# A change to a kernel

A Trainium2 kernel in raw Bass. Each change is traced through the code before it is run; then its result is given, and at the end why.

## The inputs

From the reference program:

~~~python
D_MODEL = 1024
BATCH = 1
SEQ = 512
DEPTH = 1
DEC_BATCH = 8
DEC_SEQ = 4
PAST_LEN = 2048
PAGE_SIZE = 128
HEAD_DIM = 64
NSA_HEADS = 8
NSA_KV_HEADS = 2
NSA_REP = NSA_HEADS // NSA_KV_HEADS
CMP_STRIDE = 16
CMP_BLOCK = 2 * CMP_STRIDE
CMP_HIDDEN = 2 * HEAD_DIM
SEL_BLOCK = 64
SEL_TOPN = 16
NSA_WINDOW = 512
NSA_QBLOCK = 64
DIL_HEADS = 4
DIL_CONFIGS = ((128, 1), (512, 4), (2048, 16))
N_DIL = 3
DIL_QBLOCK = 128
ROPE_THETA = 500000.0
ROPE_DIM = HEAD_DIM // 4
N_GROUPS = 4
EXPERTS_PER_GROUP = 8
N_EXPERTS = N_GROUPS * EXPERTS_PER_GROUP
EXPERT_TOPK = 2
EXPERT_FF = 256
MOE_BLOCK = 128
RMS_EPS = 1e-6
NSA_Q_DIM = NSA_HEADS * HEAD_DIM
NSA_KV_DIM = NSA_KV_HEADS * HEAD_DIM
DIL_DIM = DIL_HEADS * HEAD_DIM
SPLIT_POINTS = (NSA_Q_DIM,
                NSA_Q_DIM + 6 * NSA_KV_DIM,
                NSA_Q_DIM + 6 * NSA_KV_DIM + 3 * NSA_HEADS,
                NSA_Q_DIM + 6 * NSA_KV_DIM + 3 * NSA_HEADS + 3 * N_DIL * DIL_DIM)
~~~

The reference program's inputs, by name, type and shape:

~~~text
x_prompt: float32 [1, 512, 1024]
x_sample: float32 [8, 4, 1024]
cache_nsa_paged: float32 [1, 160, 128, 4, 2, 64]
cache_nsa_win: float32 [1, 8, 512, 2, 2, 64]
cache_dil_w128: float32 [1, 8, 128, 2, 4, 64]
cache_dil_w512: float32 [1, 8, 512, 2, 4, 64]
cache_dil_w2048: float32 [1, 8, 2048, 2, 4, 64]
page_table: int32 [8, 16]
norm_mix: float32 [1, 1024]
w_in: float32 [1, 1024, 5656]
cmp_pe_k: float32 [1, 32, 64]
cmp_w1_k: float32 [1, 2048, 128]
cmp_w2_k: float32 [1, 128, 64]
cmp_pe_v: float32 [1, 32, 64]
cmp_w1_v: float32 [1, 2048, 128]
cmp_w2_v: float32 [1, 128, 64]
w_branch_nsa: float32 [1, 512, 1024]
w_branch_dil: float32 [1, 256, 1024]
w_out: float32 [1, 1024, 1024]
norm_ffn: float32 [1, 1024]
router_grp_w: float32 [1, 1024, 4]
router_grp_b: float32 [1, 4]
router_exp_w: float32 [1, 1024, 32]
router_exp_b: float32 [1, 32]
expert_w_up: float32 [1, 32, 1024, 512]
expert_w_down: float32 [1, 32, 256, 1024]
norm_final: float32 [1024]
~~~

## The kernel

This version passes the check below. Parts that the changes do not touch are left out, as marked.

~~~python
import concourse.bass as bass
from concourse import mybir
from contextlib import ExitStack
import numpy as np
F32, I32, BF16 = mybir.dt.float32, mybir.dt.int32, mybir.dt.bfloat16
ALU, ACT, AX = mybir.AluOpType, mybir.ActivationFunctionType, mybir.AxisListType
P = 128
D = 1024
KD = D // P
TP, BS, SS = 512, 8, 4
TS = BS * SS
T = TP + TS
NT = TP // P
ROWS = [P] * NT + [TS]
# ... lines 15 to 36 left out
MAXOVER = (2 * T - 1) // BLK
# ... lines 38 to 62 left out
MERGE_RING = 3
class Link:
    def __init__(self, eng, sem, base=None):
        self.eng, self.sem, self.base, self.n = eng, sem, base, 0
    def __call__(self, ins):
        self.n += 1
        ins.then_inc(self.sem, 1)
        if self.base is None:
# ... lines 71 to 86 left out
class Program:
# ... lines 88 to 97 left out
    def ps(self, ctx, name, shape):
        return ctx.enter_context(self.nc.psum_tensor(name, shape, F32))
# ... lines 100 to 107 left out
            def _(sp):
                sp.nop()
# ... lines 110 to 112 left out
    def credit(self):
        with self.nc.Block() as block:
            @block.sync
            def _(sp):
                for s in self.uncredited:
# ... lines 118 to 129 stand in the diff
            s_ev = self.sem(f"{tag}_hT_written")
            s_rms = self.sem(f"{tag}_rms_ready")
            s_dve = self.sem(f"{tag}_dve_chain")
            s_st = self.sem(f"{tag}_h_stored")
            with nc.Block() as block:
                @block.sync
                def _(sp):
                    if on_sync is not None:
                        on_sync(sp)
                    if h_store is not None:
                        for t in range(NT + 1):
                            sp.wait_ge(s_h, t + 1)
                            sp.dma_start(h_store[t * P:t * P + ROWS[t], :], h[:ROWS[t], t, :]).then_inc(s_st, 16)
                        sp.wait_ge(s_st, 16 * (NT + 1))
                @block.scalar
                def _(act):
                    for t in range(NT + 1):
                        if s_x is not None:
# ... lines 148 to 153 left out
                        act.activation(ms[:ROWS[t], t:t + 1], ms[:ROWS[t], t:t + 1], ACT.Sqrt,
                                       bias=self.eps[:ROWS[t], :], scale=1.0 / D).then_inc(s_rms, 1)
                    if split is not None:
                        for t in range(NT + 1):
                            for half in range(2):
                                act.wait_ge(s_tp, 2 * t + half + 1)
                                act.copy(split[1](t)[:, 4 * half:4 * half + 4, :],
                                         tp[:, 2 * (t % 2) + half, :, :ROWS[t]]).then_inc(s_ev, 1)
                @block.gpsimd
                def _(pool):
                    if on_pool is not None:
                        on_pool(pool)
                def evacuate(dve, link, t):
                    n = ROWS[t]
                    if split is not None:
                        rest, whole = split
# ... lines 170 to 175 left out
                        dve.wait_ge(s_tp, 2 * t + half + 1)
                        dve.tensor_copy(hT[:, 4 * half:4 * half + 4, t * P:t * P + n],
                                        tp[:, 2 * (t % 2) + half, :, :n]).then_inc(s_ev, 1)
# ... lines 179 to 186 stand in the diff
                        dve.wait_ge(s_rms, t + 1)
                        inv = ms[:n, NT + 1 + t:NT + 2 + t]
                        link(dve.reciprocal(inv, ms[:n, t:t + 1]))
                        dve.scalar_tensor_tensor(h[:n, t, :], xt[:n, t, :], inv, gain[:n, :],
                                                 ALU.mult, ALU.mult).then_inc(s_h, 1)
# ... lines 192 to 203 stand in the diff
                        if t >= 2:
                            pe.wait_ge(s_ev, 2 * t - 2)
                        for k in range(KD):
                            ins = pe.transpose(tp[:, 2 * (t % 2) + k // 4, k % 4, :n],
                                               h[:n, t, k * P:(k + 1) * P], self.ident[:n, :n])
                            if k % 4 == 3:
                                ins.then_inc(s_tp, 1)
    def project(self, hT, hT_rest, w, wu, wr, s_w, rows, src, tables_loaded):
# ... lines 212 to 215 left out
        with ExitStack() as s:
# ... lines 217 to 223 left out
            self.s_mw = [self.sem(f"merge_w_loaded{j}") for j in range(MERGE_RING)]
            self.credit()
            with nc.Block() as block:
                @block.sync
                def _(sp):
# ... lines 229 to 236 left out
                    for m in range(MERGE_RING):
# ... lines 238 to 275 left out
                def _(act):
                    with act.Fori(0, TURNS) as i:
                        for u in range(2):
                            copies(act, 0, act.copy, s_act, u, i)
                    copies(act, 0, act.copy, s_act, 0, TURNS)
                @block.vector
                def _(dve):
                    def split(u, k):
                        dve.wait_ge(s_w[u], 16 * k + 16 + CREDIT)
                        upper_part(dve, wu[:, u], w[:, u]).then_inc(s_up, 1)
                        dve.wait_ge(s_up, 2 * k + u + 1 + CREDIT)
                        rest_part(dve, wr[:, u], w[:, u], wu[:, u]).then_inc(s_sp, 1)
                    split(0, 0)
                    with dve.Fori(0, TURNS) as i:
                        split(1, i)
                        copies(dve, 1, dve.tensor_copy, s_dve, 0, i)
                        split(0, i + 1)
                        copies(dve, 1, dve.tensor_copy, s_dve, 1, i)
                    copies(dve, 1, dve.tensor_copy, s_dve, 0, TURNS)
    def load_merge_w(self, sp, m):
        c = C_MRG + m * P
        sp.dma_start(self.merge_w[:, m % MERGE_RING], self.i["w_in"][0][:, c:c + P].rearrange("(k p) c -> p k c", p=P)
                     ).then_inc(self.s_mw[m % MERGE_RING], 16)
    def finish_rows(self, rows, qrot, src, kcT, vc, hT, hT_rest, sg):
# ... lines 300 to 302 left out
        with ExitStack() as s:
# ... lines 304 to 306 left out
            kp = self.ps(s, "pc_kp", [P, 512])
            b = self.compress_buffers(s, "pc", n, tp, hp, kp, self.lsem("pc_transposed"),
# ... lines 309 to 314 left out
            s_mu = self.sem("merge_w_upper_ready")
            s_ms = self.sem("merge_w_split")
            s_mm = self.sem("merge_half_summed")
# ... lines 318 to 323 stand in the diff
                def _(sp):
                    def next_merge_w(ms):
                        for m in ms:
                            sp.wait_ge(s_mm, 2 * (m - MERGE_RING) + 2)
# ... lines 328 to 359 left out
                def _(pe):
                    def merge_gate(m):
                        pe.wait_ge(s_ms, m + 1)
                        q = m % MERGE_RING
                        for half in range(2):
# ... lines 365 to 367 left out
                            tok = slice(half * HT, (half + 1) * HT)
                            for c in range(KD):
                                ins = product_of_parts(pe, mg[n % 3][:, 0:HT],
# ... lines 371 to 377 stand in the diff
                        merge_gate(m)
                @block.scalar
                def _(act):
# ... lines 381 to 389 left out
                    for t in range(NT + 1):
                        act.copy(qrot[:ROWS[t], t, :], rows[:ROWS[t], t, 0:QD]).then_inc(s_qc, 1)
                    for t in range(NT + 1):
# ... lines 393 to 398 stand in the diff
                    for j in range(2):
                        act.wait_ge(s_mst[j], 16 * KD)
                def rotate(eng, which, n, t, r):
# ... lines 402 to 420 left out
                def _(dve):
                    def split_merge_w(m):
                        q = m % MERGE_RING
                        dve.wait_ge(self.s_mw[q], 16 * (m // MERGE_RING) + 16)
                        if m >= MERGE_RING:
                            dve.wait_ge(s_mm, 2 * (m - MERGE_RING) + 2)
                        upper_part(dve, self.merge_w_upper[:, q], self.merge_w[:, q]).then_inc(s_mu, 1)
                        dve.wait_ge(s_mu, m + 1)
                        rest_part(dve, self.merge_w_rest[:, q], self.merge_w[:, q], self.merge_w_upper[:, q]).then_inc(s_ms, 1)
# ... lines 430 to 432 left out
                    def between_copies(kg):
                        if kg == 0:
                            rotate_dil(0)
                        else:
                            split_merge_w(kg + 2)
# ... lines 438 to 445 stand in the diff
                        rotate_dil(t)
                        split_merge_w(2 * t + 4)
                        split_merge_w(2 * t + 5)
                    for m in range(14, 2 * KD):
                        split_merge_w(m)
                @block.gpsimd
                def _(pool):
                    for t in range(NT + 1):
                        m = ROWS[t]
                        rotate(pool, 0, 2 * t, t, rows[:m, t, C_KS:C_KS + 4 * KVD].rearrange(
                            "p (a x h d) -> p a x h d", a=2, x=2, d=HD)[:, :, 0])
                        pool.wait_ge(s_qc, t + 1 + CREDIT)
                        pool.nop(nofuse=True)
                        rotate(pool, 0, 2 * t + 1, t, qrot[:m, t, :].rearrange("p (a h d) -> p a h d", a=1, d=HD))
# ... lines 460 to 468 left out
    def first_loads(self, rows, gain, w):
# ... lines 470 to 473 left out
        s_id, s_gain, s_eps = self.sem("identity_loaded"), self.sem("gain_loaded"), self.sem("eps_and_zeros_ready")
        s_cmp, s_m, s_c = self.sem("cmp_w_loaded"), self.sem("masks_loaded"), self.sem("tables_loaded")
        s_cast = self.sem("masks_cast")
        self.s_pages = self.sem("page_table_loaded")
        self.credit()
# ... lines 479 to 492 stand in the diff
                dve.memset(self.w2k[:, :, :], 0.0).then_inc(s_eps, 1)
        def load_tables(sp):
# ... lines 495 to 499 left out
                sp.dma_start(self.page_rows[c:P:8, 0, :], self.i["page_table"].rearrange("b p -> p b"),
                             allow_slow_non_contiguous=True).then_inc(self.s_pages, 16)
# ... lines 502 to 515 stand in the diff
                    ins = pe.matmul(bp[:, 64 + kv:65 + kv], self.w1[:, kv, j, :], self.peT[:, kv, j:j + 1],
                                    start=j == 0, stop=j == 15)
            ins.then_inc(s_bp, 1)
        def pe_copied(dve, bp):
            dve.wait_ge(s_bp, 1)
            dve.tensor_copy(self.peT[:, :, :], bp[:, 0:32].rearrange("p (a j) -> p a j", a=2)).then_inc(s_bd, 1)
        def bias_copied(dve, bp):
# ... lines 523 to 532 stand in the diff
        return self.ks[:parts, a:a + n]
    def r(self, name):
        a, n = R_AT[name]
# ... lines 536 to 539 left out
    def compress_buffers(self, s, tag, n, tp, hp, kp, s_tp, s_ev, tp_per=8, ev_per=4):
        b = dict(n=n, tp=tp, hp=hp, kp=kp, s_tp=s_tp, s_ev=s_ev, tp_per=tp_per, ev_per=ev_per)
# ... lines 542 to 548 left out
    def compress_pe(self, pe, b, src, call, src_ready, beside=None):
        n = b["n"]
        e0 = b["ev_per"] * call + b["ev_per"] - 4
        def transposes(kg):
            src_ready(kg)
            for half in range(2):
                pe.wait_ge(b["s_ev"][half], e0 + kg + CREDIT)
                for jj in range(4):
                    ins = pe.transpose(b["tp"][half][:, jj * n:(jj + 1) * n], src(kg, 4 * half + jj),
                                       self.ident[:n, :n])
                ins.then_inc(b["s_tp"], 1)
        def hidden(kg):
# ... lines 561 to 563 left out
            for j in range(16):
                ins = pe.matmul(b["hp"][kg % 2][:, 0:n - 1], self.w1[:, kg // 2, j, :],
# ... lines 566 to 568 left out
        for kg in range(4):
            if kg < 3:
                transposes(kg + 1)
            if beside is not None:
                beside(kg)
            hidden(kg)
        if beside is not None:
            beside(4)
        pe.wait_ge(b["s_g"], 4 * call + 4 + CREDIT)
        pe.wait_ge(b["s_out"], 2 * call + CREDIT)
        for g in range(2):
            pe.matmul(b["kp"][:, 0:n - 1], self.w2k[:, g, :], b["hid"][:, g, 0:n - 1], start=g == 0, stop=g == 1)
        for g in range(2):
            ins = pe.matmul(b["kp"][0:n - 1, P + g * HD:P + (g + 1) * HD], b["hid"][:, 2 + g, 0:n - 1],
# ... lines 583 to 593 left out
    def compress_act(self, act, b, call, beside=None):
# ... lines 595 to 602 left out
        for kg in range(4):
            if kg < 3:
                self.compress_copies(act, act.copy, b, 1, kg + 1, call)
            if beside is not None:
                beside(kg)
            gelu(kg)
    def compress_dve(self, dve, b, call, kT, v, beside=None):
        n = b["n"]
        for kg in range(4):
            self.compress_copies(dve, dve.tensor_copy, b, 0, kg, call)
            if beside is not None:
                beside(kg)
        dve.wait_ge(b["s_kv"], call + 1 + CREDIT)
        dve.tensor_copy(kT, b["kp"][:, 0:n - 1]).then_inc(b["s_out"], 1)
        dve.tensor_copy(v, b["kp"][0:n - 1, P:2 * P]).then_inc(b["s_out"], 1)
    def prompt_nsa(self, rows, qrot, kcT, vc, o_tok):
# ... lines 619 to 621 left out
        with ExitStack() as s:
# ... lines 623 to 664 left out
            with nc.Block() as block:
                @block.tensor
                def _(pe):
                    for j, c in enumerate((C_KS, C_KW)):
                        for t in range(NT):
                            ins = pe.transpose(PT[j][:, t * P:(t + 1) * P], rows[:, t, c:c + KVD], self.ident[:, :])
# ... lines 671 to 674 left out
                    with pe.Fori(0, REP) as r:
# ... lines 676 to 678 left out
                        for j in range(2):
                            for t in range(NT):
                                ins = pe.transpose(PT[j][:, t * P:(t + 1) * P], stq[:, j, t, :], self.ident[:, :])
# ... lines 682 to 700 left out
                        def trans(u):
                            g, i = divmod(u, NT)
                            pe.wait_ge(s_ex, U * r + u + 1 + CREDIT)
                            for j, copied in enumerate((s_pd, s_pa)):
                                pe.wait_ge(copied, U * r + u + CREDIT)
                                for kb in range(i + 1):
                                    ins = pe.transpose(PT[j][:, kb * P:(kb + 1) * P],
                                                       ex[:, u % 2, j, kb * P:(kb + 1) * P], self.ident[:, :])
                                ins.then_inc(s_t, 1)
                        def pv(u):
# ... lines 711 to 714 left out
                            for j, (c, copied) in enumerate(((C_VS, s_pd), (C_VW, s_pa))):
# ... lines 716 to 729 left out
                        for g in range(KVH):
                            ins = pe.transpose(CT[:, g, :],
                                               cx[:, g * NT:(g + 1) * NT, :].rearrange("p u c -> p (u c)"), self.ident[:, :])
# ... lines 733 to 740 left out
                def _(sp):
                    sp.dma_start(self.ks[:, :], self.c["sample"]).then_inc(s_ks, 16)
                    sp.wait_ge(s_z, 1 + CREDIT)
                    for i in range(NT):
                        sp.dma_start(vcz[32 * i:32 * i + NC, i, :], vc[:, :]).then_inc(s_vz, 16)
                    with sp.Fori(0, REP) as r:
                        sp.wait_ge(s_qt, 2 * r + 2 + CREDIT)
                        for j in range(BS // REP):
                            self.move_cache(sp, "cache_dil_w2048", "dil2048_sample", BS // REP * r + j)
                    sp.wait_ge(s_ks, 16 + CREDIT)
                @block.gpsimd
                def _(pool):
                    pool.memset(vcz[:, :, :], 0.0).then_inc(s_z, 1)
                    pool.memset(cx[:, :, :], 0.0).then_inc(s_z, 1)
                    pool.memset(qT[:, :, :, :], 0.0).then_inc(s_z, 1)
                    with pool.Fori(0, REP) as r:
                        pool.wait_ge(s_qt, 2 * r + CREDIT)
                        pool.nop(nofuse=True)
                        for j, src in ((1, qrot), (0, rows)):
                            q = src[:, 0:NT, 0:QD].rearrange("p t (g x) -> p t g x", g=KVH)[:, :, :, bass.ds(r * HD, HD)]
                            pool.tensor_copy(stq[:, j].rearrange("p t (g d) -> p t g d", g=KVH), q).then_inc(s_st, 1)
# ... lines 762 to 855 left out
    def prompt_dilated(self, rows, o_tok):
# ... lines 857 to 859 left out
        with ExitStack() as s:
# ... lines 861 to 887 left out
            with nc.Block() as block:
                @block.sync
                def _(sp):
                    with sp.Fori(0, 2) as jp:
                        sp.wait_ge(s_qt, 6 * jp + 6 + CREDIT)
                        for j in range(BS // 2):
                            for src, dst in (("cache_dil_w512", "dil512_sample"), ("cache_dil_w128", "dil128_sample"),
                                             ("cache_nsa_win", "nsa_win_sample")):
                                self.move_cache(sp, src, dst, BS // 2 * jp + j)
                    sp.wait_ge(self.s_rows_out, 16 * self.n_rows_out)
                @block.gpsimd
                def _(pool):
                    pool.memset(qT[:, :, :, :], 0.0).then_inc(s_z, 1)
                    with pool.Fori(0, 2) as jp:
                        pool.wait_ge(s_qt, 6 * jp + CREDIT)
                        pool.nop(nofuse=True)
                        for g in range(3):
                            for qk in range(2):
                                c = col_q(g) + qk * DD
                                pool.tensor_copy(stq[:, qk, g], rows[:, 0:NT, bass.ds(c + jp * P, P)]).then_inc(s_st, 1)
                @block.tensor
                def _(pe):
                    pe.wait_ge(s_z, 1 + CREDIT)
                    with pe.Fori(0, 2) as jp:
                        pe.wait_ge(s_pc[0], 2 * U * jp + CREDIT)
                        pe.wait_ge(s_pc[1], U * jp + CREDIT)
                        for m in range(6):
# ... lines 915 to 918 left out
                            for t in range(NT):
                                ins = pe.transpose(PT[:, m % 2, t * P:(t + 1) * P], stq[:, qk, g, t, :], self.ident[:, :])
# ... lines 921 to 936 left out
                        def trans(u):
                            hh, i = divmod(u, NT)
                            pe.wait_ge(s_ex, U * jp + u + 1 + CREDIT)
                            for g in (1, 2, 0):
# ... lines 941 to 947 left out
                                for a in range(len(blocks(i, g))):
                                    ins = pe.transpose(out[:, a * P:(a + 1) * P], ex[:, u % 2, g, a * P:(a + 1) * P],
                                                       self.ident[:, :])
                                ins.then_inc(s_t, 1)
                        def pv(u):
# ... lines 953 to 956 left out
                            for g in (1, 2, 0):
                                kb = blocks(i, g)
                                c = col_q(g) + 2 * DD
                                for a, b in enumerate(kb):
# ... lines 961 to 1045 left out
    def prompt_outputs_transposed(self, o_tok, oT):
# ... lines 1047 to 1049 left out
        with ExitStack() as s:
# ... lines 1051 to 1053 left out
            with nc.Block() as block:
                @block.tensor
                def _(pe):
                    for c in range(C):
                        if c >= 2:
                            pe.wait_ge(s_ev, c - 1)
                        for t in range(NT):
                            ins = pe.transpose(tp[:, c % 2, t * P:(t + 1) * P], o_tok[:, t, c * P:(c + 1) * P], self.ident[:, :])
                        ins.then_inc(s_tp, 1)
                @block.vector
                def _(dve):
                    dve.wait_ge(self.s_pages, 8 * 16)
                    dve.tensor_scalar(ix[:, 1, :], ix[:, 0, :], float(PAGE // STRIDE), self.k("chunk_in_page"),
                                      ALU.mult, ALU.add).then_inc(s_ix, 1)
                    for c in range(C):
                        dve.wait_ge(s_tp, c + 1)
                        dve.tensor_copy(oT[:, c, 0:TP], tp[:, c % 2, :]).then_inc(s_ev, 1)
    def sample_queries(self, rows, qrot):
# ... lines 1072 to 1074 left out
        with ExitStack() as s:
# ... lines 1076 to 1087 left out
            jobs = [(tl, j, kind, src) for tl in range(2) for j, (kind, src) in enumerate(srcs)]
            turned = [n for n, job in enumerate(jobs) if job[2] != "gate"]
            def turns_before(n):
                return sum(m < n for m in turned)
            with nc.Block() as block:
                @block.tensor
                def _(pe):
                    cols = [C_KS, C_KW] + [col_q(g) + DD + ch * P for g in range(3) for ch in range(2)]
                    for j, c in enumerate(cols):
                        ins = pe.transpose(nk[:, j, :], rows[:TS, t, c:c + P], self.ident[:TS, :TS])
                    ins.then_inc(s_nk, 1)
                    for n in range(len(jobs) + 2):
# ... lines 1100 to 1105 left out
                        if n - 2 in turned:
# ... lines 1107 to 1111 left out
                            for ch in range(1 if kind == "nsa" else 2):
                                ins = pe.transpose(tr[before % 2][:, ch * P:(ch + 1) * P],
                                                   (red[:, m % 4, :] if kind == "nsa" else row[:, m % 4, ch * P:(ch + 1) * P]),
                                                   self.ident[:, :])
                            ins.then_inc(s_tr, 1)
                @block.scalar
                def _(act):
                    for m in turned:
                        tl, j, kind, _ = jobs[m]
                        before = turns_before(m)
                        act.wait_ge(s_tr, before + 1)
                        if kind == "nsa":
                            act.copy(self.qT_nsa[:, tl, j, :], tr[before % 2][:, 0:P]).then_inc(s_cp, 1)
                        else:
                            act.copy(self.qT_dil[:, tl, 2 * (j - 2):2 * (j - 2) + 2, :],
                                     tr[before % 2][:, 0:2 * P].rearrange("p (a r) -> p a r", a=2)).then_inc(s_cp, 1)
# ... lines 1128 to 1155 left out
                def _(pool):
                    pool.tensor_copy(self.vnew[:, 0:KVD], rows[:TS, t, C_VS:C_VS + KVD]).then_inc(s_vn, 1)
                    pool.tensor_copy(self.vnew[:, KVD:2 * KVD], rows[:TS, t, C_VW:C_VW + KVD]).then_inc(s_vn, 1)
                    for g in range(3):
                        c = col_q(g) + 2 * DD
                        pool.tensor_copy(self.vnew[:, 2 * KVD + g * DD:2 * KVD + (g + 1) * DD],
                                         rows[:TS, t, c:c + DD]).then_inc(s_vn, 1)
    def sample_dilated(self, oT):
# ... lines 1164 to 1167 left out
        with ExitStack() as s:
# ... lines 1169 to 1215 left out
            with nc.Block() as block:
                @block.sync
                def _(sp):
                    with sp.Fori(0, 2) as i:
                        for b in range(4):
                            n = i * 4 + b
                            sp.wait_ge(s_pv[b], i + CREDIT)
                            sp.nop(nofuse=True)
                            sp.dma_start(kv12[:, b, 0], caches[1][bass.ds(n, 1)].rearrange("o (c j) x -> c (o j) x", j=4)).then_inc(s_l1[b], 16)
                            sp.dma_start(kv12[:, b, 1], caches[2][bass.ds(n, 1)].rearrange("o (c j) x -> c (o j) x", j=16)[:, 0:SS, :]).then_inc(s_ld[b], 16)
                            sp.dma_start(kvw[:, b], win[bass.ds(n, 1)].rearrange("o (c j) x -> c (o j) x", j=4)).then_inc(s_ld[b], 16)
                            sp.dma_start(kv0[:, b], caches[0][bass.ds(n, 1)].rearrange("o c x -> c (o x)")).then_inc(s_ld[b], 16)
                @block.tensor
                def _(pe):
                    with pe.Fori(0, 2) as i:
# ... lines 1231 to 1279 left out
                        pe.transpose(tq[0:TS, 3 * P:4 * P], ew[:, 512:544], self.ident[:, :]).then_inc(s_tp2, 1)
# ... lines 1281 to 1314 left out
                def _(act):
                    with act.Fori(0, 2) as i:
                        copies(act, act.copy, 1, i)
                        act.wait_ge(s_nm, i + 1 + CREDIT)
                        act.activation(e[:, :], e[:, :], ACT.Exp, bias=st[:, 2:3], scale=SCALE, accum_out=st[:, 4:5])
                        act.activation(ew[:, :], ew[:, :], ACT.Exp, bias=st[:, 3:4], scale=SCALE,
                                       accum_out=st[:, 5:6]).then_inc(s_ex, 1)
                        act.wait_ge(s_tp2, 3 * i + 2 + CREDIT)
                        act.copy(pTw[:, :], tp[1][:, :]).then_inc(s_pt, 1)
                        act.wait_ge(s_tp2, 3 * i + 3 + CREDIT)
                        act.copy(pTn[:, :, :], tq[0:TS, :].rearrange("p (a r) -> p a r", a=4)).then_inc(s_pt, 1)
# ... lines 1326 to 1368 left out
    def sample_nsa(self, oT):
# ... lines 1370 to 1375 left out
        with ExitStack() as s:
# ... lines 1377 to 1396 left out
            kp = self.ps(s, "sn_kp", [P, 512])
# ... lines 1398 to 1427 left out
            with nc.Block() as block:
# ... lines 1429 to 1457 left out
                def _(pe):
                    with pe.Fori(0, 2) as i:
# ... lines 1460 to 1489 left out
                        for q in (4, 0, 1, 2, 3):
# ... lines 1491 to 1494 left out
                            if q == 4:
                                pe.transpose(tp[0][0:N1, 0:P], C[:, :], self.ident[:, :]).then_inc(s_t, 1)
# ... lines 1497 to 1502 left out
                        pe.transpose(mc[0:TS, 0:P], S[:, PAST:KEYS], self.ident[:, :]).then_inc(s_t, 1)
# ... lines 1504 to 1589 left out
                        link(dve.tensor_tensor(big[:, 1, :], big[:, 1, :], k("before"), ALU.mult))
# ... lines 1591 to 1635 left out
    def mix(self, oT, x2, gain, places, wu, wd):
# ... lines 1637 to 1640 left out
        with ExitStack() as s:
# ... lines 1642 to 1654 left out
            s_gain = self.sem("ffn_gain_loaded")
# ... lines 1656 to 1660 left out
            with nc.Block() as block:
                @block.sync
                def _(sp):
# ... lines 1664 to 1675 left out
                    sp.dma_start(gain[:, :], self.i["norm_ffn"][0].partition_broadcast(P)).then_inc(s_gain, 16)
# ... lines 1677 to 1679 left out
                    sp.dma_start(bias[:, 0:NG], self.i["router_grp_b"][0].partition_broadcast(P)).then_inc(self.s_router, 16)
                    sp.dma_start(bias[:, NG:NG + NE], self.i["router_exp_b"][0].partition_broadcast(P)).then_inc(self.s_router, 16)
# ... lines 1682 to 1689 left out
                def _(pe):
                    for m in range(KD):
                        if m % HK == 0:
                            pe.wait_ge(s_w[m // HK], 32)
                        for p, (c0, n) in enumerate(products):
# ... lines 1695 to 1715 left out
                def _(pool):
                    pool.memset(self.no_token[:, :], NOBODY).then_inc(s_z, 1)
# ... lines 1718 to 1738 left out
            return s_gain
    def route(self, h2T, wt, dest, blk, turns):
# ... lines 1741 to 1744 left out
        with ExitStack() as s:
# ... lines 1746 to 1761 left out
            sq = sb("before", [P, NE, NE])
# ... lines 1763 to 1783 left out
            with nc.Block() as block:
                @block.tensor
                def _(pe):
                    pe.wait_ge(self.s_router, 80)
                    for t in range(NTT):
                        for k in range(KD):
                            ins = pe.matmul(ps[:, t, :], h2T[:, k, t * P:(t + 1) * P], wr[:, k, :], start=k == 0, stop=k == KD - 1)
                    ins.then_inc(s_l, 1)
                    pe.wait_ge(s_oh, 1)
                    for t in range(NTT + 1):
                        for u in range(min(t, NTT)):
                            ins = pe.matmul(pp[:, t, :], r("ones"), both[:, u, :], start=u == 0, stop=t == NTT and u == NTT - 1)
                        if t < NTT:
                            ins = pe.matmul(pp[:, t, :], r("earlier"), both[:, t, :], start=t == 0, stop=True)
                    ins.then_inc(s_pp, 1)
                @block.scalar
                def _(act):
                    act.wait_ge(s_sub, 1)
                    act.activation(gx[:, :, :], gx[:, :, :], ACT.Exp).then_inc(s_e, 1)
                    act.wait_ge(s_sub, 2)
                    act.activation(sc[:, 5, :], sc[:, 5, :], ACT.Exp).then_inc(s_e, 1)
                @block.vector
                def _(dve):
# ... lines 1807 to 1844 left out
                    for j in range(2, -(-T // BLK)):
# ... lines 1846 to 1868 left out
                def _(pool):
                    pool.wait_ge(s_ds, 2)
                    pool.wait_ge(self.s_zs, 16)
                    for t in range(NT + 1):
                        for j in range(2):
                            pool.indirect_dma_start(self.tok_d, bass.IndirectOffsetOnAxis(ap=dest[:ROWS[t], j, t:t + 1], axis=0),
                                                    self.token_ids[:ROWS[t], t, j, :], None).then_inc(self.s_sc, 16)
    def experts(self, wu, wd, blk, turns):
# ... lines 1877 to 1879 left out
        with ExitStack() as s:
            ix = self.sb(s, "ex_tokens", [P, 2, 2], I32)
            iy = self.sb(s, "ex_places", [P, 2, 2], I32)
            hg = self.sb(s, "ex_h", [P, 2, D])
# ... lines 1884 to 1887 left out
            ys = self.sb(s, "ex_y", [P, 2, D])
# ... lines 1889 to 1909 left out
            with nc.Block() as block:
# ... lines 1911 to 1935 left out
                def _(pool):
                    def gather(q, k):
# ... lines 1938 to 1942 left out
                        pool.indirect_dma_start(hg[:, q, :], None, self.h2_d,
                                                bass.IndirectOffsetOnAxis(ap=ix[:, q, 0:1], axis=0),
                                                bounds_check=T - 1, oob_is_err=False).then_inc(s_hg[q], 16)
                    def scatter(q, k):
# ... lines 1947 to 1955 left out
                        pool.indirect_dma_start(self.y_d, bass.IndirectOffsetOnAxis(ap=iy[:, q, 1:2], axis=0), ys[:, q, :], None,
                                                bounds_check=2 * T - 1, oob_is_err=False).then_inc(s_y[q], 16)
# ... lines 1958 to 1976 left out
                def _(pe):
                    def turn_h(q, k):
                        pe.wait_ge(s_hg[q], 16 * k + 16)
                        for half in range(2):
                            pe.wait_ge((s_hd, s_ha)[half], 2 * k + q + CREDIT)
                            pe.nop(nofuse=True)
                            for c in range(4 * half, 4 * half + 4):
                                ins = pe.transpose(tp[:, half, (c % 4) * P:(c % 4 + 1) * P], hg[:, q, c:D:KD], self.ident[:, :])
                            ins.then_inc((s_t0, s_th[q])[half], 1)
                    def up_proj(q, k):
# ... lines 1987 to 1989 left out
                        for c in range(KD):
                            for u, r in enumerate(sides):
                                ins = pe.matmul(up_ps[r, q, :], hT[:, q, c, r], wu[:, q, u, c, :], start=c == 0, stop=c == KD - 1)
                        ins.then_inc(s_up[q], 1)
                    def turn_act(q, k):
# ... lines 1995 to 1997 left out
                        for c in range(2):
                            ins = pe.transpose(tq[:, c * P:(c + 1) * P], ac[:, q, c:FF:2], self.ident[:, :])
                        ins.then_inc(s_ta, 1)
                    def down_proj(q, k):
# ... lines 2002 to 2005 left out
                        for half in range(2):
                            for c in range(2):
                                for u, r in enumerate(sides):
# ... lines 2009 to 2057 left out
                def _(dve):
# ... lines 2059 to 2064 left out
                    def copy_y(q, k):
                        dve.wait_ge(s_dn[q], k + 1 + CREDIT)
                        dve.wait_ge(s_y[q], 16 * k + 16)
                        dve.tensor_copy(ys[:, q, 512:D], dn_ps[:, 1, :]).then_inc(s_yd, 1)
# ... lines 2069 to 2081 left out
    def finish(self, x2, wt):
# ... lines 2083 to 2085 left out
        with ExitStack() as s:
            yg = self.sb(s, "fi_y", [P, NT + 1, 2, D])
            gain = self.sb(s, "fi_gain", [P, D])
            sq = self.sb(s, "fi_sq", [P, D])
# ... lines 2090 to 2094 left out
            with nc.Block() as block:
                @block.vector
                def _(dve):
                    link = Link(dve, s_d)
                    def norm(t):
# ... lines 2100 to 2102 left out
                        dve.scalar_tensor_tensor(x2[:n, t, :], x2[:n, t, :], ms[:n, 1, t:t + 1], gain[:n, :],
# ... lines 2104 to 2119 left out
                def _(act):
                    for t in range(NT + 1):
                        n = ROWS[t]
                        act.wait_ge(s_x, t + 1)
                        act.activation(sq[:n, :], x2[:n, t, :], ACT.Square, accum_out=ms[:n, 0, t:t + 1]).then_inc(s_sq, 1)
                        act.wait_ge(s_sq, t + 1)
                        act.activation(ms[:n, 0, t:t + 1], ms[:n, 0, t:t + 1], ACT.Sqrt, bias=self.eps[:n, :],
                                       scale=1.0 / D).then_inc(s_r, 1)
                @block.sync
                def _(sp):
                    for t in range(NT + 1):
                        sp.dma_start(yg[:ROWS[t], t, :, :], self.y_d[2 * t * P:2 * (t * P + ROWS[t]), :].rearrange("(r j) f -> r j f", j=2)
                                     ).then_inc(s_y[t], 16)
                    sp.dma_start(gain[:, :], self.i["norm_final"].partition_broadcast(P)).then_inc(s_g, 16)
                    for t in range(NT + 1):
                        sp.wait_ge(s_o, t + 1)
                        sp.dma_start(y_out[t], x2[:ROWS[t], t, :]).then_inc(s_st, 16)
                    sp.wait_ge(s_st, 16 * (NT + 1))
                    sp.wait_ge(self.s_moved, 16 * self.n_moved)
def shape_constants():
# ... lines 2140 to 2159 left out
    return {"route": route_constants(), "sample": sample_constants(), "cos_sin": cs, "masks": masks, "ident": np.eye(P, dtype=np.float32)}
# ... lines 2161 to 2197 left out
def route_constants():
# ... lines 2199 to 2205 left out
    put("is_token", r + P * np.arange(NT + 1)[None] < T)
# ... lines 2207 to 2216 left out
def decoder_layer(nc, ins, consts, outs):
    with ExitStack() as ctx:
        p = Program(nc, ins, consts, outs, ctx)
        p.merge_d = nc.dram_tensor("merge_gates_scratch", (2 * KD, P, T), F32).ap()
        p.h2_d = nc.dram_tensor("h2_scratch", (T, D), F32).ap()
        p.y_d = nc.dram_tensor("y_scratch", (2 * T, D), F32).ap()
# ... lines 2223 to 2227 left out
        p.ident = p.sb(ctx, "ident", [P, P])
        p.eps = p.sb(ctx, "eps", [P, 1])
        p.merge_w_rest = p.parts_place("merge_w_rest", [P, MERGE_RING, KD, P])
        p.merge_w = p.place_at("merge_w", [P, MERGE_RING, KD, P])
        oT = p.sb(ctx, "oT", [P, (QD + DD) // P, T])
        sample = ctx.enter_context(ExitStack())
        hT_rest = p.parts_place("hT_rest", [P, KD, T])
# ... lines 2235 to 2247 left out
        p.w1 = p.sb(sample, "cmp_w1", [P, 2, 16, P])
# ... lines 2249 to 2253 left out
        p.qT_dil = p.sb(dilated, "qT_dil", [P, 2, 6, P])
# ... lines 2255 to 2258 left out
        rows = p.sb(rows_life, "rows", [P, NT + 1, C_MRG])
# ... lines 2260 to 2263 left out
        p.merge_w_upper = p.parts_place("merge_w_upper", [P, MERGE_RING, KD, P], skip=4 * QR)
# ... lines 2265 to 2268 left out
        vc = p.sb(rows_life, "prompt_vc", [NCH_P - 1, KVD])
        with ExitStack() as source:
            pc_src = p.sb(source, "prompt_cmp_source", [NCH_P, 4, STRIDE, HD])
# ... lines 2272 to 2278 stand in the diff
                split = (hT_rest, lambda t: rows[:, t, 0:KD * ROWS[t]].rearrange("p (k r) -> p k r", k=KD))
                p.norm_transpose("mix", rows[:, :, 0:D], rows[:, :, D:2 * D], rows[:, 2, 2 * D:3 * D], gain,
                                 s_x, s_gain, hT, split=split, **beside)
                p.project(hT, hT_rest, w, w_upper, w_rest, s_w, rows, pc_src, tables_loaded)
            staged = p.qT_dil[:, :, :, :].rearrange("p t a r -> p (t a r)")[:, 0:2 * T].rearrange("p (j t) -> p j t", j=2)
# ... lines 2284 to 2295 left out
        x2 = p.sb(ctx, "x2", [P, NT + 1, D])
# ... lines 2297 to 2303 left out
        wd = p.sb(ctx, "ex_w_down", [P, 2, 2, 2, D])
        with ExitStack() as s:
# ... lines 2306 to 2309 left out
            gain = p.sb(s, "gain_ffn", [P, D])
            s_gain = p.mix(oT, x2, gain, mixing, wu, wd)
            h2T = p.sb(s, "h2T", [P, KD, (NT + 1) * P])
            h2 = p.sb(s, "h2", [P, NT + 1, D])
            squares = p.sb(s, "ffn_squares", [P, D])
            p.norm_transpose("ffn", x2, h2, squares, gain, None, s_gain, h2T, h_store=p.h2_d,
                             on_pool=lambda pool: pool.memset(h2T[:, :, T:(NT + 1) * P], 0.0))
# ... lines 2317 to 2319 left out
OUTS = [
    ("y_prompt", (1, TP, D)), ("y_sample", (BS, SS, D)),
# ... lines 2322 to 2327 left out
INS = ["x_prompt", "x_sample", "cache_nsa_paged", "cache_nsa_win", "cache_dil_w128", "cache_dil_w512",
       "cache_dil_w2048", "page_table", "norm_mix", "w_in", "cmp_pe_k", "cmp_w1_k", "cmp_w2_k", "cmp_pe_v",
# ... lines 2330 to 2349 left out
~~~

## The check

Each version is built for the chip and then run in the instruction-level simulator with its race detector on. The run must end, and the outputs must be finite and agree with the reference within bounds. A version can fail by a data race, a semaphore race, a deadlock, NaN or inf, wrong values, a read of memory that it has not written, or a refusal by the build. The simulator fills memory that was never written with NaN and refuses most reads of bytes that still belong to an earlier tile. The race detector takes semaphore waits and drains, with what follows from them, as order. Queue order serves between TensorE's matmuls and transposes, except in the row-tile case below; on another engine it does not order a compute instruction's write after an earlier compute instruction's read, whatever the distance. It also counts as data races, when nothing orders them, two engines on one PSUM bank and 32-partition quadrant, reads included; two matmuls from different row tiles of one tiling mode into one bank and quadrant; and two Pool instructions in which different Q7 cores both read or both write the same 16 partitions, the cores being counted from each operand's start partition. A wait on an engine's compute instruction covers its earlier compute instructions. Most reads of SBUF or PSUM bytes last written under another tensor's name are refused, padding included.

## Change 1, to the kernel above

~~~diff
--- before.py
+++ after.py
@@ -118,12 +118,11 @@
                     sp.sem_inc(s, CREDIT)
         self.uncredited = []
     def norm_transpose(self, tag, xt, h, sq, gain, s_x, s_gain, hT, h_store=None, on_sync=None, on_pool=None,
-                       beside_pe=None, beside_dve=None, split=None):
+                       s_ident=None, split=None):
         nc = self.nc
         with ExitStack() as s:
             ms = self.sb(s, f"{tag}_ms", [P, 2 * (NT + 1)])
             tp = self.ps(s, f"{tag}_tp", [P, 4, 4, P])
-            bp = self.ps(s, f"{tag}_beside_ps", [P, 512]) if beside_pe else None
             s_sq = self.sem(f"{tag}_squares_summed")
             s_h = self.sem(f"{tag}_h_ready")
             s_tp = self.sem(f"{tag}_transposed")
@@ -179,8 +178,6 @@
                 @block.vector
                 def _(dve):
                     link = Link(dve, s_dve)
-                    if beside_dve is not None:
-                        beside_dve[0](dve, bp)
                     dve.wait_ge(s_gain, 16)
                     for t in range(NT + 1):
                         n = ROWS[t]
@@ -192,12 +189,10 @@
                         if t > 0:
                             evacuate(dve, link, t - 1)
                     evacuate(dve, link, NT)
-                    if beside_dve is not None:
-                        beside_dve[1](dve, bp)
                 @block.tensor
                 def _(pe):
-                    if beside_pe is not None:
-                        beside_pe(pe, bp)
+                    if s_ident is not None:
+                        pe.wait_ge(s_ident, 16)
                     for t in range(NT + 1):
                         n = ROWS[t]
                         pe.wait_ge(s_h, t + 1)
@@ -318,6 +313,7 @@
             s_sg = self.sem("merge_gate_half_ready")
             s_mst = [self.sem(f"merge_gates_stored{j}") for j in range(2)]
             HT = T // 2
+            pe_rows_turned, pe_copied, bias_pe, bias_copied, bias_ready = self.bias_steps
             self.credit()
             with nc.Block() as block:
                 @block.sync
@@ -371,7 +367,9 @@
                                                        (self.merge_w_upper[:, q, c, :], self.merge_w_rest[:, q, c, :]),
                                                        (hT[:, c, tok], hT_rest[:, c, tok]), c == 0, c == KD - 1)
                             ins.then_inc(s_mm, 1)
+                    pe_rows_turned(pe, kp)
                     merge_gate(0)
+                    bias_pe(pe, kp)
                     self.compress_pe(pe, b, lambda kg, j: src[:, kg, 2 * j:2 * j + 2, :].rearrange("c a d -> c (a d)"), 0,
                                      lambda kg: None, lambda kg: merge_gate(kg + 1))
                     for m in range(6, 2 * KD):
@@ -393,6 +391,7 @@
                         g = rows[:ROWS[t], t, C_GATE:C_DIL]
                         act.activation(g, g, ACT.Sigmoid).then_inc(s_gt, 1)
                     merge_sigmoid(0)
+                    bias_ready(act)
                     self.compress_act(act, b, 0, lambda kg: merge_sigmoid(kg + 1))
                     for m in range(5, 2 * KD):
                         merge_sigmoid(m)
@@ -438,8 +437,11 @@
                         if kg == 3:
                             rotate_dil(1)
                             split_merge_w(6)
-                    for m in range(MERGE_RING):
-                        split_merge_w(m)
+                    split_merge_w(0)
+                    pe_copied(dve, kp)
+                    split_merge_w(1)
+                    split_merge_w(2)
+                    bias_copied(dve, kp)
                     self.compress_dve(dve, b, 0, kcT, vc, between_copies)
                     split_merge_w(7)
                     for t in range(2, NT + 1):
@@ -479,14 +481,12 @@
         with nc.Block() as block:
             @block.sync
             def _(sp):
-                sp.dma_start(self.ident[:, :], self.c["ident"]).then_inc(s_id, 16)
-                for kv, name in enumerate("kv"):
-                    sp.dma_start(self.pe_rows[:, kv, :], self.i[f"cmp_pe_{name}"][0].rearrange("(j a) d -> j (a d)", a=2)).then_inc(s_cmp, 16)
-                    sp.dma_start(self.w1[:, kv], self.i[f"cmp_w1_{name}"][0].rearrange("(j p) h -> p j h", p=P)).then_inc(s_cmp, 16)
                 for t in range(NT + 1):
                     sp.dma_start(rows[:ROWS[t], t, 0:D], self.x_src[t]).then_inc(s_x[t], 16)
-                sp.dma_start(gain, self.i["norm_mix"][0].partition_broadcast(P)).then_inc(s_gain, 16)
-                sp.wait_ge(s_id, 16)
+            @block.scalar
+            def _(act):
+                act.dma_start(gain, self.i["norm_mix"][0].partition_broadcast(P)).then_inc(s_gain, 16)
+                act.dma_start(self.ident[:, :], self.c["ident"]).then_inc(s_id, 16)
             @block.vector
             def _(dve):
                 dve.memset(self.eps[:, :], EPS).then_inc(s_eps, 1)
@@ -502,14 +502,18 @@
             for g in range(2):
                 sp.dma_start(self.w2k[:, g, g * HD:(g + 1) * HD], self.i["cmp_w2_k"][0]).then_inc(s_c, 16)
             sp.dma_start(self.w2v[:, :], self.i["cmp_w2_v"][0]).then_inc(s_c, 16)
+            for kv, name in enumerate("kv"):
+                sp.dma_start(self.pe_rows[:, kv, :], self.i[f"cmp_pe_{name}"][0].rearrange("(j a) d -> j (a d)", a=2)).then_inc(s_cmp, 16)
+                sp.dma_start(self.w1[:, kv], self.i[f"cmp_w1_{name}"][0].rearrange("(j p) h -> p j h", p=P)).then_inc(s_cmp, 16)
         def tables_loaded(sp):
             sp.wait_ge(s_c, 4 * 16)
+            sp.wait_ge(s_cmp, 4 * 16)
         s_bp, s_bd = self.sem("cmp_bias_by_pe"), self.sem("cmp_bias_by_dve")
-        def bias_pe(pe, bp):
-            pe.wait_ge(s_cmp, 4 * 16)
+        def pe_rows_turned(pe, bp):
             for kv in range(2):
                 ins = pe.transpose(bp[:, kv * 16:kv * 16 + 16], self.pe_rows[:, kv, :], self.ident[:16, :16])
             ins.then_inc(s_bp, 1)
+        def bias_pe(pe, bp):
             pe.wait_ge(s_bd, 1)
             for kv in range(2):
                 for j in range(16):
@@ -523,10 +527,14 @@
             dve.wait_ge(s_bp, 2)
             dve.tensor_copy(self.pe_bias[:, :], bp[:, 64:66]).then_inc(s_bd, 1)
         def cast_masks(pool):
+            pool.wait_ge(s_id, 16)
             pool.wait_ge(s_m, 16)
             pool.tensor_copy(self.ident_b[:, :], self.ident[:, :]).then_inc(s_cast, 1)
             pool.tensor_copy(self.masks_b[:, :], self.masks_f).then_inc(s_cast, 1)
-        beside = dict(on_sync=load_tables, on_pool=cast_masks, beside_pe=bias_pe, beside_dve=(pe_copied, bias_copied))
+        def bias_ready(act):
+            act.wait_ge(s_bd, 2)
+        self.bias_steps = pe_rows_turned, pe_copied, bias_pe, bias_copied, bias_ready
+        beside = dict(on_sync=load_tables, on_pool=cast_masks, s_ident=s_id)
         return s_w, s_x, s_gain, beside, tables_loaded
     def k(self, name, parts=P):
         a, n = K_AT[name]
@@ -2272,7 +2280,7 @@
             hT = p.sb(source, "hT_upper", [P, KD, T], F32R)
             with ExitStack() as s:
                 p.masks_f, gain = rows[:, 0, 2 * D:2 * D + MASKS_WIDTH], rows[:, 1, 2 * D:3 * D]
-                p.pe_rows = rows[0:16, 3, 2 * D:2 * D + 2 * P].rearrange("p (a c) -> p a c", a=2)
+                p.pe_rows = p.qT_dil[0:16, :, :, :].rearrange("p t a r -> p (t a r)")[:, 2 * T:2 * T + 2 * P].rearrange("p (a c) -> p a c", a=2)
                 w_rest = p.parts_place("w_in_rest", [P, 2, KD, WCH])
                 w = p.sb(s, "w_in_chunk", [P, 2, KD, WCH])
                 s_w, s_x, s_gain, beside, tables_loaded = p.first_loads(rows, gain, w)
~~~

### Trace

1. Hunks in order.
 - `norm_transpose`: drops the `bp` bank, `beside_pe` and `beside_dve`, and adds a PE wait on `s_ident`.
 - `finish_rows`: unpacks five closures. PE gets `pe_rows_turned` and `bias_pe` on bank `kp`, ACT gets `bias_ready`, and DVE gets `pe_copied` and `bias_copied` among the splits.
 - `first_loads`: gain and ident DMAs move to ACT, and the SP wait on `s_id` goes. The `pe_rows` and `w1` DMAs move to `load_tables`, with a wait in `tables_loaded`. Pool waits `s_id`.
 - `decoder_layer`: `pe_rows` becomes a view of `qT_dil`.

2. Who reads `ident` before its DMA lands, now that `sp.wait_ge(s_id, 16)` is gone? In the norm block, PE transposes read it after `pe.wait_ge(s_ident, 16)`, and `beside` passes `s_ident=s_id`. Pool's `ident_b` copy follows `pool.wait_ge(s_id, 16)`. There is one DMA of 16 on `s_id`, so 16 means landed, as the Trainium skill's DMA page states for the full count. Later blocks follow the norm block, where PE held the wait. The ffn call leaves `s_ident=None`, long after that. Closed.

3. Gain now travels on ACT's queue. Its reader is DVE, after `dve.wait_ge(s_gain, 16)`, which still stands. A plain copy is legal from ACT (HWDGE). The printed `first_loads` block has only sync and vector functions, so a scalar one does not collide. The x loads keep their own `s_x[t]`.

4. Shape of the new `pe_rows`. `qT_dil` is [128, 2, 6, 128], 1536 fp32 columns. T = 544, so the view takes 2T = 1088 to 1344, inside 1536, on partitions 0 to 15. Split a=2, c=128 gives [16, 2, 128]. The source is 32 x 64 viewed as 16 x 128, so it matches. Both `pe_rows[:, kv, :]` DMAs write under the name `qT_dil`, and the PE read uses that name too.

5. Does `staged` overwrite `pe_rows` during `finish_rows`? It is `[:, 0:2 * T]`, columns 0 to 1087, while `pe_rows` begins at 1088. The ranges are disjoint. `sample_queries` writes all of `qT_dil`, but in a later block. `w_in_chunk` and `w_in_rest` are made while `qT_dil` is alive. The addresses given by `parts_place` and `place_at` are left out, so no overlap is shown.

6. Is `pe_rows` or `w1` read before landing? Four DMAs add 64 to `s_cmp`. `tables_loaded` waits for 64 on SP and is handed to `project`; its call site is left out, but it already gates `s_c`. The first reads are in `finish_rows`, in a later block. `s_cmp` is made by `self.sem`, uncredited, and the wait has no CREDIT, which agrees. Partial counts from four DMAs in flight do no harm, because the wait takes the total.

7. PE, DVE and ACT order in `finish_rows`, by hand.
 - PE: two transposes into `kp[:, 0:32]`, the second incrementing `s_bp` to 1. Then `merge_gate(0)` waits `s_ms` >= 1, and `bias_pe` waits `s_bd` >= 1.
 - DVE: `split_merge_w(0)` sets `s_ms` to 1, and `pe_copied` waits `s_bp` 1 and sets `s_bd` to 1. Splits 1 and 2 wait only for loaded weights, since m < 3 takes no `s_mm` wait. `bias_copied` waits `s_bp` 2.
 - PE: 32 matmuls, then `s_bp` = 2.
 - DVE: `s_bd` = 2.
 - ACT: `merge_sigmoid(0)` needs the products of merge 0, then `bias_ready` waits 2.
 No edge points back: merge 0 needs only split 0, and its two halves take the first places of the `mg[n % 3]` ring. The splits keep order 0, 1, 2, so `s_mu` at m + 1 still counts right. No deadlock shows.

8. Can bank `kp` be touched by PE while DVE reads it? During `pe_copied`, PE writes the `mg` banks in `merge_gate(0)`. Its next `kp` write, the first bias matmul, comes after `s_bd` >= 1, so the read is over. During `bias_copied`, PE may already be inside `compress_pe`, writing `tp`. The next `kp` write there follows `pe.wait_ge(b["s_g"], 4 * call + 4 + CREDIT)`, with call = 0. All four increments come from ACT's gelus, and each gelu stands after `bias_ready`, whose `s_bd` >= 2 is `bias_copied` finished. The bank is covered through ACT. The `s_out` wait at CREDIT would give nothing, and none is needed from it.

9. PSUM bits. The group at column 64 runs j = 0 to 15 with start at j = 0, then column 65 does the same. The second start clears bits of a finished group; data stays, as the Trainium skill's PSUM page says (bits cleared, not data). Columns 0 to 31 were already copied. DVE reads only 0:32 and 64:66, all written. The later key matmul starts its own group. The transposes contract over 16 rows and the bias matmuls over 128, both from row 0; the second set follows a DVE completion that followed the first, so a row-tile clash is excluded.

10. `pe_bias` and `peT`. DVE writes `peT` and PE reads it after `s_bd` 1. DVE writes `pe_bias` and ACT reads it in gelu after `s_bd` 2; nothing printed on ACT before that touches it. The allocation line of `peT` is left out; the printed inner scope `s`, which closes before `finish_rows`, holds only `w_rest` and `w` besides views, so its visible lines do not free `peT`. `w1` lives in `sample`, still open. `masks_f` and gain stay in `rows` and are consumed in the norm block.

11. Semaphores and names. `s_bp` and `s_bd` are plain; waits of 1 and 2 meet one incrementing engine each. The tuple `self.bias_steps` is stored and unpacked in the same order of five. `kp` is [P, 512] fp32, one whole bank, so columns 64 to 66 fit. Removing `bp` only lowers the norm block's bank use. Operands are legal: DVE reads PSUM once per copy and writes SBUF.

12. Weighing. No printed line gives a race, cycle or stale read. The riskiest new access is PE's reuse of `kp` for compressed keys after DVE's bias read, closed by ACT's `s_bd` >= 2 followed by PE's wait on `s_g`. The remaining doubt is in unprinted placements of `peT` and of tensors near `qT_dil`. The version is expected to pass.

Verdict before the run: it passes the check (chance of passing: 84 in 100).

### Result

The version passed the check.

## Why change 1 passed

A near version failed with a data race:

~~~text
RaceCondition: Single-core race (core 0)
READ(ident) without proper synchronization with prior op WRITE(ident) that updates identity_loaded to 16, but this READ only waited on identity_loaded >= 0. The prior op is SDMA packets on HWDGE queue of Activation (qActDynamicHW) engines 0,1,2,3,4,5,6,7,8,9,10,11,12,13,14,15 (#1 on engine 0).
Prior Instruction I-83 : ACT DMACopy out=[dt.float32@ident_set:[[128, 128], [1, 128]]] in=[dt.float32@const_ident_set:[[128, 128], [1, 128]]] queue=qActDynamicHW mode=Copy oob_is_err=True cce_op=AluOpType.bypass single_packet=False ant_dge_precooked=True  update:S[identity_loaded]+=16
[cut]
~~~

From that version to this one:

~~~diff
--- before.py
+++ after.py
@@ -192,4 +192,6 @@
                 @block.tensor
                 def _(pe):
+                    if s_ident is not None:
+                        pe.wait_ge(s_ident, 16)
                     for t in range(NT + 1):
                         n = ROWS[t]
~~~

The easiest place to break was the first read of `ident` by PE. The change moves the load to ACT, `act.dma_start(self.ident[:, :], self.c["ident"]).then_inc(s_id, 16)`, and removes `sp.wait_ge(s_id, 16)`, which had held the loading block until the matrix was there. The norm block's transposes then need their own wait. They take `self.ident[:n, :n]` after `pe.wait_ge(s_h, t + 1)`, and that count shows that rows of h are ready, not that the identity has landed.

The near version lacks only `pe.wait_ge(s_ident, 16)` and its guard. Its message names READ(ident) against the ACT DMACopy I-83, with `identity_loaded` waited on only to 0. The reader's instruction is cut off; it is likely the first PE transpose, since the added lines are on PE. Pool's `pool.wait_ge(s_id, 16)` stands in both versions and did not cover PE.

In this version `s_ident=s_id` passes through `beside`, and one DMA supplies the 16. The rule comes from the message and from the Trainium skill's DMA page: the data has landed once the full increment has arrived. The end of the loading block, without a wait, was not enough in the near run.

On a chip. No chip run of this version is shown, and a pass in the simulator leaves that open.

The trace in hindsight. Step 2 decided it: it names the removed SP wait, PE's new wait on `s_ident` and Pool's own wait. Step 12 ranks another access as riskiest, but the near run's fault is the one step 2 closes.

Step 7 is false in "Splits 1 and 2 wait only for loaded weights": each also runs `dve.wait_ge(s_mu, m + 1)`, values 2 and 3, met by DVE's own upper part just before, so the conclusion stands.

Step 8's "All four increments come from ACT's gelus" and step 7's places in the `mg` ring rest on left-out lines. The pass settles, for the simulator, the doubts of steps 5, 10 and 12 about the placement of `peT` and the tensors near `qT_dil`.

To carry over. When a load's wait at the end of its block is removed, list every engine that reads the loaded tensor in the next block or later, and find on each a wait for the full DMA count, or an order behind the load's completion that follows from waits and drains. A wait on another operand of the same instruction, or one engine's wait beside it, does not by itself cover the load.
